# A change to a kernel

A Trainium2 kernel in Tile. Each change is traced through the code before it is run; then its result is given, and at the end why.

## The inputs

From the reference program:

~~~python
D_MODEL = 1024
BATCH = 1
SEQ = 512
DEPTH = 1
SB_HEADS = 16
SB_HEAD_DIM = 64
SB_WIDTH = SB_HEADS * SB_HEAD_DIM
RET_HEADS = 4
RET_QK_DIM = 256
RET_V_DIM = 2 * RET_QK_DIM
RET_QK_WIDTH = RET_HEADS * RET_QK_DIM
RET_V_WIDTH = RET_HEADS * RET_V_DIM
N_BRANCH = 2
BLOCK = 128
D_FF = -(-8 * D_MODEL // (3 * 256)) * 256
ROPE_BASE = 10000.0
EPS = 1e-6
N_MOD = 6
IN_SPLITS = (SB_WIDTH, 2 * SB_WIDTH, 3 * SB_WIDTH,
             3 * SB_WIDTH + RET_QK_WIDTH,
             3 * SB_WIDTH + 2 * RET_QK_WIDTH,
             3 * SB_WIDTH + 2 * RET_QK_WIDTH + RET_V_WIDTH,
             3 * SB_WIDTH + 2 * RET_QK_WIDTH + 2 * RET_V_WIDTH)
IN_WIDTH = 3 * SB_WIDTH + 2 * RET_QK_WIDTH + 2 * RET_V_WIDTH + N_BRANCH * D_MODEL
CHUNK = 64
D_MIX = D_MODEL
A_HEADS = 8
A_HEAD_DIM = 64
A_WIDTH = A_HEADS * A_HEAD_DIM
IDX_HEADS = 8
IDX_DIM = 32
TOPK_MAX = 256
B_HEADS = 4
B_KEY_DIM = 64
B_VAL_DIM = 128
B_WIDTH = B_HEADS * B_VAL_DIM
B_KEY_WIDTH = B_HEADS * B_KEY_DIM
def setup_inputs(seed=0):
    out = dict(first_inputs(seed))
    for name, value in second_inputs(seed + 1).items():
        if name != "x":
            out[name + "_2"] = value
    return out
def setup_inputs(seed=0):
    import zlib
    import numpy as np
    out = dict(_drawn_inputs(seed))
    spreads = {}
    factors = {'g_norm1': 2.819,
     'b_branch': 8.0,
     'g_norm2': 2.822,
     'b_gate_2': 8.0,
     'gla_norm_2': 6.794,
     'rel_bias_2': 3.732,
     'norm_ffn_2': 3.945,
     'norm_final_2': 2.834}
    for name, (base, spread) in spreads.items():
        noise = np.random.default_rng([zlib.crc32(name.encode()), seed]).standard_normal(out[name].shape)
        drawn = base * np.exp(spread * noise) if base else spread * noise
        out[name] = jnp.asarray(drawn.astype(out[name].dtype))
    for name, factor in factors.items():
        out[name] = (out[name] * factor).astype(out[name].dtype)
    return out
~~~

## The kernel

This version passes the check below. Parts that the changes do not touch are left out, as marked.

~~~python
from collections import deque
from contextlib import ExitStack, nullcontext
import numpy as np
import concourse.bass as bass
import concourse.tile as tile
from concourse import mybir
F32 = mybir.dt.float32
F32R = mybir.dt.float32r
BF16 = mybir.dt.bfloat16
U8 = mybir.dt.uint8
AF = mybir.ActivationFunctionType
ALU = mybir.AluOpType
PSUM = bass.MemoryType.PSUM
DRAM = bass.MemoryType.DRAM
T = 512
D = 1024
KD = D // 128
FF = 2816
KF = FF // 128
EPS = 1e-6
NEG = -1e30
C_COS, C_SIN, C_DEC, C_RST, C_ONEHOT = 0, 512, 1024, 3072, 3584
C_EYE, C_CHUNK, C_GLA = 3968, 4096, 4224
C_W = 4736
def constants():
    c = np.zeros((128, C_W), np.float32)
    p = np.arange(128)
    t = np.arange(T)
    inv = np.float32(10000.0) ** (-np.arange(0, 256, 2, dtype=np.float32) / np.float32(256))
    ang = inv[:, None] * t.astype(np.float32)[None, :]
    c[:, C_COS:C_COS + T] = np.cos(ang)
    c[:, C_SIN:C_SIN + T] = np.sin(ang)
    dist = t[None, :] - p[:, None]
    for h in range(4):
        lg = np.log(1.0 - 2.0 ** (-5.0 - h))
        c[:, C_DEC + h * T:C_DEC + (h + 1) * T] = np.where(dist >= 0, np.exp(np.maximum(dist, 0) * lg), 0.0) / 16.0
    c[:, C_RST:C_RST + T] = (t % 64 != 0)[None, :]
    i = np.arange(384)
    rel = np.where(i < 256, i - 128, i - 512)
    n = np.abs(rel)
    nf = np.maximum(n, 1).astype(np.float32)
    large = 8 + (np.log(nf / np.float32(8)) / np.float32(np.log(16.0)) * np.float32(8)).astype(np.int32)
    bucket = np.where(rel > 0, 16, 0) + np.where(n < 8, n, np.minimum(large, 15))
    c[0:32, C_ONEHOT:C_ONEHOT + 384] = bucket[None, :] == np.arange(32)[:, None]
    c[:, C_EYE:C_EYE + 128] = np.eye(128)
    c[:, C_CHUNK:C_CHUNK + 128] = np.where(p[None, :] // 64 <= p[:, None] // 64, 0.0, -NEG)
    blk = (p[:, None] // 64 == p[None, :] // 64) & (p[:, None] <= p[None, :])
    c[:, C_GLA:C_GLA + T] = np.tile(blk, (1, 4))
    return c
VECS = [("c", 8), ("b_ada", 48), ("g_norm1", 8), ("b_branch", 16), ("g_norm2", 8), ("g_final", 8),
        ("norm_mix_2", 8), ("gla_norm_2", 4), ("norm_ffn_2", 8), ("b_gate_2", 2)]
VOFF = {}
_o = 0
for _n, _k in VECS:
    VOFF[_n] = _o
    _o += _k
NVEC = _o
SLOTS = {"p": 32, "q": 36, "t": 12, "k": 3, "raw": 3, "wh": 3, "wl": 3}
STEP = 0.65
SB_FILL = (1.14, 1.12, 0.46)
T_FILL = (1.8, 2.35, 0.74)
G_FILL = 2.6
D_FILL = (1.2, 0.65, 0.84)
X_EARLY = 4
N_DIRECT = 2
class Feed:
    def __init__(self):
        self.q = deque()
        self.debt = 0.0
    def add(self, key, gen):
        self.q.append((key, gen))
    def step(self):
        key, gen = self.q[0]
        try:
            self.debt -= next(gen)
        except StopIteration:
            self.q.popleft()
    def fill(self, us):
        self.debt += us
        while self.debt > 0 and self.q:
            self.step()
        if not self.q:
            self.debt = 0.0
    def has(self, key):
        return any(k == key for k, _ in self.q)
    def need(self, key):
        while self.has(key):
            self.step()
        self.debt = max(self.debt, 0.0)
    def drain(self):
        while self.q:
            self.step()
        self.debt = 0.0
def run(gen):
    for _ in gen:
        pass
def build(tc, A, dump=None):
    nc = tc.nc
    with ExitStack() as es:
        P = es.enter_context(tc.tile_pool(name="sb", bufs=1))
        PS = es.enter_context(tc.tile_pool(name="ps", bufs=1, space=PSUM))
        DR = es.enter_context(tc.tile_pool(name="dr", bufs=1, space=DRAM))
        def new(tag, dt=F32):
            return P.tile([128, T], dt, tag=tag, name=tag, bufs=SLOTS[tag])
        def psum(tag):
            n = {"g": 3, "z": 2, "r": 2, "o": 1}[tag]
            return PS.tile([128, T], F32, tag=tag, name="ps_" + tag, bufs=n)
        def wtile(tag, shape, dt):
            return P.tile(shape, dt, tag=tag, name=tag, bufs=SLOTS[tag])
        def small(name, w, dt=F32, bufs=1):
            return P.tile([128, w], dt, tag=name, name=name, bufs=bufs)
        def f(x):
            return x.bitcast(F32)
        def show(name, tiles):
            if dump is not None:
                dump(nc, name, tiles)
        def split(src, hi, lo):
            nc.scalar.copy(hi, src)
            nc.vector.tensor_sub(lo, src, f(hi))
        def split_new(src, tag):
            hi = new(tag, F32R)
            lo = new(tag, F32R)
            split(src, hi, lo)
            return hi, lo
        def mm3(ps, lh, ll, rh, rl, start, stop):
            nc.tensor.matmul(ps, lh, rh, start=start, stop=False)
            nc.tensor.matmul(ps, lh, rl, start=False, stop=False)
            nc.tensor.matmul(ps, ll, rh, start=False, stop=stop)
        low_engine = {"e": nc.vector}
        def weights(w, k0, kn, c0, ncol):
            raw = wtile("raw", [128, kn, ncol], F32)
            nc.sync.dma_start(raw, w[k0 * 128:(k0 + kn) * 128, c0:c0 + ncol].rearrange("(k p) n -> p k n", p=128))
            wh = wtile("wh", [128, kn, ncol], F32R)
            wl = wtile("wl", [128, kn, ncol], F32R)
            nc.scalar.copy(wh, raw)
            low_engine["e"].tensor_tensor(out=wl, in0=raw, in1=f(wh), op=ALU.subtract)
            return wh, wl
        def ksteps(kt, step):
            return [(b, min(step, kt - b)) for b in range(0, kt, step)]
        def gemm(w, kt, c0, X, evac, n0=0, k0w=0, tag="g"):
            ps = [psum(tag) for _ in range(2)]
            for b, kn in ksteps(kt, 4):
                wh, wl = weights(w, k0w + b, kn, c0, 256)
                for n, i in ((n, i) for i in range(kn) for n in range(2)) if kt == 4 else \
                        ((n, i) for n in range(2) for i in range(kn)):
                    s, k = slice(n * 128, n * 128 + 128), b + i
                    mm3(ps[n], wh[:, i, s], wl[:, i, s], X[k][0], X[k][1], b + i == 0, b + i == kt - 1)
                    if b + i == kt - 1:
                        evac(n0 + n, ps[n])
                    yield STEP
        def gemm_tok(w, c0, X, evac):
            ps = [psum("g") for _ in range(2)]
            for k0 in (0, 4):
                wh, wl = weights(w, k0, 4, c0, 256)
                for t in range(4):
                    o = ps[t // 2][:, (t % 2) * 256:(t % 2) * 256 + 256]
                    ts = slice(t * 128, t * 128 + 128)
                    for i in range(4):
                        k = k0 + i
                        xh, xl = X[k]
                        nc.tensor.matmul(o, xh[:, ts], wh[:, i], start=k == 0 and t % 2 == 0, stop=False)
                        nc.tensor.matmul(o, xh[:, ts], wl[:, i], start=False, stop=False)
                        nc.tensor.matmul(o, xl[:, ts], wh[:, i], start=False, stop=k == KD - 1 and t % 2 == 1)
                        if k == KD - 1 and t % 2 == 1:
                            for u in (t - 1, t):
                                evac(u, ps[u // 2][:, (u % 2) * 256:(u % 2) * 256 + 256])
                        yield STEP / 2
        HS = (slice(0, 256), slice(256, 512))
        def gemm_halves(w, kt, c0, ncol, X, evac, mid=None, n0=0):
            step = 1024 // ncol
            nt = ncol // 128
            ws = [weights(w, b, kn, c0, ncol) for b, kn in ksteps(kt, step)]
            for hf in range(2):
                ps = [psum("gz"[hf]) for _ in range(nt)]
                for j, (b, kn) in enumerate(ksteps(kt, step)):
                    wh, wl = ws[j]
                    for n in range(nt):
                        s = slice(n * 128, n * 128 + 128)
                        for i in range(kn):
                            k = b + i
                            mm3(ps[n][:, 0:256], wh[:, i, s], wl[:, i, s], X[k][0][:, HS[hf]], X[k][1][:, HS[hf]],
                                k == 0, k == kt - 1)
                        if k == kt - 1:
                            evac(n0 + n, hf, ps[n][:, 0:256])
                if mid is not None:
                    mid(hf)
        def const(name, off, w, rows=128, eng=None):
            t = new("k")[:, 0:w] if name is None else small(name, w)
            (eng or nc.gpsimd).dma_start(t[0:rows], A["consts"][0:rows, off:off + w])
            return t
        warm = small("warm", 1)
        nc.vector.memset(warm, 0.0)
        nc.scalar.activation(warm, warm, AF.Sigmoid)
        eye = const("eye", C_EYE, 128, eng=nc.scalar)
        vrows = [new("k")[:, 0:128] for _ in range(2)]
        for i, (n, k) in enumerate(VECS):
            o = VOFF[n] - (0 if i < 3 else 64)
            nc.scalar.dma_start(vrows[i > 2][o:o + k], A[n].rearrange("(k p) -> k p", p=128))
        ones = small("ones", 1)
        nc.vector.memset(ones, 1.0)
        half = small("half", 16)
        nc.vector.memset(half, -0.5)
        def rsqrt_cols(out, src, n, scale):
            t = small("ms", 16, bufs=2)
            nc.vector.tensor_scalar(t[:, :n], src, scale, EPS, op0=ALU.mult, op1=ALU.add)
            nc.gpsimd.tensor_tensor(out=out, in0=t[:, :n], in1=half[:, :n], op=ALU.pow)
        def spread(ps, col, c0=0, n=4):
            for t in range(n):
                nc.tensor.matmul(ps[:, t * 128:t * 128 + 128], col[:, c0 + t:c0 + t + 1].to_broadcast([128, 128]), eye,
                                 start=True, stop=True)
        def colsum(ps, c0, srcs, n=4):
            for t in range(n):
                for i, s in enumerate(srcs):
                    nc.tensor.matmul(ps[:, c0 + t:c0 + t + 1], s[:, t * 128:t * 128 + 128], ones[:, 0:1],
                                     start=i == 0, stop=i == len(srcs) - 1)
        w_ada4 = A["w_ada"].rearrange("(k p) (g n) -> p k g n", p=128, n=D)
        def ada_load(k, k0):
            tag = "raw" if k0 == 0 or k % 2 == 0 else "q" if k == 1 else "wl"
            n = 2 if tag == "q" else 4
            rows = []
            for j in range(k0, k0 + 4, n):
                raw = (new(tag) if n == 2 else wtile(tag, [128, 1024], F32)).rearrange("p (k n) -> p k n", n=256)
                for g in range(2):
                    nc.sync.dma_start(raw[:, :, g * 128:g * 128 + 128], w_ada4[:, j:j + n, g, k * 128:(k + 1) * 128])
                rows += [raw[:, i] for i in range(n)]
            return rows
        xr = []
        first = ada_load(0, 0)
        for t in range(4):
            xt = wtile("wh" if t < 3 else "wl", [128, D], F32)
            nc.sync.dma_start(xt, A["x"][t * 128:(t + 1) * 128])
            xr.append(xt)
        cols = small("cols", NVEC)
        def vec_cols(b):
            n = (64, NVEC - 64)[b]
            ps = psum("o")
            nc.tensor.transpose(ps[:, 0:n], vrows[b][0:n], eye[0:n, 0:n])
            nc.vector.tensor_copy(cols[:, 64 * b:64 * b + n], ps[:, 0:n])
        vec_cols(0)
        def col(n, i):
            return cols[:, VOFF[n] + i:VOFF[n] + i + 1]
        cact = small("cact", 8)
        nc.scalar.activation(cact, cols[:, 0:8], AF.Sigmoid)
        nc.vector.tensor_mul(cact, cact, cols[:, 0:8])
        bsc1 = small("bsc1", 8)
        nc.vector.tensor_scalar(bsc1, cols[:, VOFF["b_ada"] + 8:VOFF["b_ada"] + 16], 1.0, None, op0=ALU.add)
        w_in = A["w_in"]
        mod = small("mod", 48)
        def ada_part(raws, acc):
            for k in range(KD):
                w, c = raws[k], cact[:, k:k + 1]
                if k == 0:
                    nc.vector.tensor_scalar(acc, w, c, None, op0=ALU.mult)
                else:
                    nc.vector.scalar_tensor_tensor(out=acc, in0=w, scalar=c, in1=acc, op0=ALU.mult, op1=ALU.add)
        def ada_total(acc):
            ps = psum("o")
            for i in range(2):
                nc.tensor.matmul(ps[:, i:i + 1], acc[:, i * 128:i * 128 + 128], ones[:, 0:1], start=True, stop=True)
            return ps
        def arrive(k):
            raws = (first if k == 0 else ada_load(k, 0)) + ada_load(k, 4)
            wr = [new("q"), new("q")]
            nc.sync.dma_start(wr[0], w_in[k * 128:(k + 1) * 128, 0:512])
            last = nc.sync.dma_start(wr[1][:, 0:256], w_in[k * 128:(k + 1) * 128, 1024:1280])
            acc = new("t")[:, 0:256]
            ada_part(raws, acc)
            return acc, wr, last
        coming = [arrive(0)]
        xT = []
        def x_turn(k):
            ps = psum("rrgggzzr"[k])
            for t in range(4):
                nc.tensor.transpose(ps[:, t * 128:t * 128 + 128], xr[t][:, k * 128:k * 128 + 128], eye)
            xk = new("p")
            nc.scalar.copy(xk, ps)
            xT.append(xk)
        for k in range(X_EARLY):
            x_turn(k)
        ss = small("ss", 4)
        for t in range(4):
            junk = wtile("wl", [128, D], F32)
            if t % 2 == 0:
                nc.scalar.activation(junk, xr[t], AF.Square, accum_out=ss[:, t:t + 1])
            else:
                nc.vector.tensor_tensor_reduce(out=junk, in0=xr[t], in1=xr[t], op0=ALU.mult, op1=ALU.add, scale=1.0,
                                               scalar=0.0, accum_out=ss[:, t:t + 1])
        rx = small("rx", 4)
        rsqrt_cols(rx, ss, 4, 1.0 / D)
        R0 = new("t")
        rps = psum("r")
        spread(rps, rx)
        nc.scalar.copy(R0, rps)
        for k in range(X_EARLY, KD):
            x_turn(k)
        pending = []
        def ada_finish():
            while pending:
                c, acc = pending.pop()
                ps = ada_total(acc)
                nc.vector.tensor_add(mod[:, c:c + 2], ps[:, 0:2], cols[:, VOFF["b_ada"] + c:VOFF["b_ada"] + c + 2])
        def ada_pair(c):
            raws = []
            for k0 in (0, 4):
                raw = wtile("raw", [128, 4, 256], F32)
                nc.sync.dma_start(raw, A["w_ada"][k0 * 128:k0 * 128 + 512, c * 128:c * 128 + 256]
                                  .rearrange("(k p) n -> p k n", p=128))
                raws += [raw[:, i] for i in range(4)]
            acc = small("adaacc", 256, bufs=2)
            ada_part(raws, acc)
            ada_finish()
            pending.append((c, acc))
        ada_left = list(range(16, 48, 2))
        def ada_next():
            if ada_left:
                ada_pair(ada_left.pop(0))
            else:
                ada_finish()
        def norm_mod(x, R, a, shift, out, sl=slice(0, T)):
            t = new("t")[:, sl]
            nc.vector.scalar_tensor_tensor(out=t, in0=x[:, sl], scalar=a, in1=R, op0=ALU.mult, op1=ALU.mult)
            hi, lo = out[0][:, sl], out[1][:, sl]
            if shift is None:
                split(t, hi, lo)
            else:
                nc.scalar.activation(hi, t, AF.Identity, bias=shift)
                nc.vector.scalar_tensor_tensor(out=lo, in0=t, scalar=shift, in1=f(hi), op0=ALU.add, op1=ALU.subtract)
        def pair(tag):
            return new(tag, F32R), new(tag, F32R)
        H = []
        a1 = small("a1", 8)
        acc = [psum("g") for _ in range(3)] + [psum("z") for _ in range(2)] + [psum("r")]
        def modulated(k):
            ps = ada_total(coming[k][0])
            nc.vector.tensor_add(mod[:, k:k + 1], ps[:, 0:1], col("b_ada", k))
            nc.vector.scalar_tensor_tensor(out=a1[:, k:k + 1], in0=ps[:, 1:2], scalar=bsc1[:, k:k + 1],
                                           in1=col("g_norm1", k), op0=ALU.add, op1=ALU.mult)
            H.append(pair("p"))
            if k < N_DIRECT:
                norm_mod(xT[k], R0, a1[:, k:k + 1], mod[:, k:k + 1], H[k])
                return
            t = new("t")
            nc.scalar.activation(t, xn[k], AF.Identity, scale=a1[:, k:k + 1], bias=mod[:, k:k + 1])
            split(t, *H[k])
        xn = {}
        ws = {}
        def w_split(k):
            wr = coming[k][1]
            wh = wtile("wh", [128, 1024], F32R)
            wl = wtile("wl", [128, 1024], F32R)
            for r, o, n in ((wr[0], 0, 512), (wr[1], 512, 256)):
                nc.scalar.copy(wh[:, o:o + n], r[:, 0:n])
                nc.gpsimd.tensor_tensor(out=wl[:, o:o + n], in0=r[:, 0:n], in1=f(wh[:, o:o + n]), op=ALU.subtract)
            ws[k] = wh, wl
        def x_norm(k):
            if k >= N_DIRECT:
                xn[k] = new("p")
                nc.gpsimd.tensor_tensor(out=xn[k], in0=xT[k], in1=R0, op=ALU.mult)
        x_norm(0)
        w_split(0)
        modulated(0)
        x_norm(1)
        coming.append(arrive(1))
        for k in range(KD):
            if k + 2 < KD:
                coming.append(arrive(k + 2))
                x_norm(k + 2)
            if k + 1 < KD:
                w_split(k + 1)
                modulated(k + 1)
            wh, wl = ws[k]
            for n, off in enumerate((0, 128, 512, 640, 256, 384)):
                s = slice(off, off + 128)
                mm3(acc[n], wh[:, s], wl[:, s], H[k][0], H[k][1], k == 0, k == KD - 1)
        last_load = coming[-1][2]
        vec_cols(1)
        show("hT", H)
        xspill = DR.tile([KD, 128, T], F32, name="xspill")
        with tc.issue_after(last_load.ins):
            for k in range(KD):
                nc.sync.dma_start(xspill[k], xT[k])
        def q_stack(ps, out, scale=1.0):
            for e in range(2):
                hr, lr = slice(64 * e, 64 * e + 64), slice(64 - 64 * e, 128 - 64 * e)
                t = new("q", F32R)
                nc.scalar.activation(t[hr], ps[hr], AF.Copy, scale=scale)
                nc.vector.scalar_tensor_tensor(out=t[lr], in0=ps[hr], scalar=scale, in1=f(t[hr]), op0=ALU.mult,
                                               op1=ALU.subtract)
                out.append(t)
        def k_stack(ps, out):
            lo = new("q", F32R)
            for e in range(2):
                hr, lr = slice(64 * e, 64 * e + 64), slice(64 - 64 * e, 128 - 64 * e)
                t = new("q", F32R)
                nc.scalar.copy(t[hr], ps[hr])
                nc.scalar.copy(t[lr], ps[hr])
                nc.vector.tensor_sub(lo[hr], ps[hr], f(t[hr]))
                out.append((t, lo))
        def scores(z, W, ts, qs, ks, h):
            r = slice(64 * (h % 2), 64 * (h % 2) + 64)
            nc.tensor.matmul(z[:, 0:W], qs[h][:, ts], ks[h][0][:, 0:W], start=True, stop=False)
            nc.tensor.matmul(z[:, 0:W], qs[h][r, ts], ks[h][1][r, 0:W], start=False, stop=True)
        def v_stack(tag):
            dst = [new(tag, F32R).rearrange("p (h d) -> p h d", d=128) for _ in range(4)]
            def ev(t, ps):
                p4 = ps.rearrange("p (h d) -> p h d", d=64)
                nc.scalar.copy(dst[t][:, :, 0:64], p4)
                nc.vector.tensor_sub(dst[t][:, :, 64:128], p4, f(dst[t][:, :, 0:64]))
            return dst, ev
        def turn(blocks, rhs, out):
            for j in range(4):
                W = (4 - j) * 128
                tp = psum("r")
                for i in range(j, 4):
                    o, src = tp[:, (i - j) * 128:(i - j) * 128 + 128], blocks[i][:, j * 128:j * 128 + 128]
                    if rhs is None:
                        nc.tensor.transpose(o, src, eye)
                    else:
                        nc.tensor.matmul(o, src, rhs[:, i * 128:i * 128 + 128], start=True, stop=True)
                ah, al = new("t", F32R), new("t", F32R)
                split(tp[:, 0:W], ah[:, 0:W], al[:, 0:W])
                out.append((ah, al))
                yield
        pairbuf = {}
        def weigh(at, vs, h, tag):
            o = psum("o")
            for j in range(4):
                W = (4 - j) * 128
                for p in ((0, 1) if j == 0 else (1, 0)):
                    w = 128 if p == 0 else 64
                    nc.tensor.matmul(o[0:w, j * 128:T], vs[j][:, h % 4, 0:w], at[j][p][:, 0:W],
                                     start=j == 0 and p == 0, stop=j == 3 and p == 0)
            if h % 2 == 0:
                pairbuf["s"] = new("t")
            s = pairbuf["s"]
            low = new("t")
            nc.scalar.copy(low[0:64], o[64:128])
            nc.vector.tensor_add(s[64 * (h % 2):64 * (h % 2) + 64], o[0:64], low[0:64])
            return split_new(s, tag) if h % 2 else None
        bg = Feed()
        low_engine["e"] = nc.vector
        qs, ks, vs = [], [], {}
        def ev_q(n, ps):
            q_stack(ps, qs)
        def ev_k(n, ps):
            k_stack(ps, ks)
        for n in (0, 1):
            ev_q(n, acc[n])
            ev_k(n, acc[2 + n])
        for n in (4, 5):
            ev_q(n, acc[n])
        for g in range(4):
            if g > 1:
                bg.add("qk%d" % g, gemm(w_in, KD, 256 * g, H, ev_q))
            if g > 0:
                bg.add("qk%d" % g, gemm(w_in, KD, 1024 + 256 * g, H, ev_k))
            def later(g=g):
                vs[g], ev = v_stack("q")
                yield from gemm_tok(w_in, 2048 + 256 * g, H, ev)
            bg.add("v%d" % g, later())
        def gates(c0, boff, tag, out):
            def ev(n, ps):
                out[n] = new(tag)
                nc.scalar.activation(out[n], ps, AF.Sigmoid, bias=col("b_branch", boff + n))
            for c in range(4):
                yield from gemm(w_in, KD, c0 + 256 * c, H, ev, n0=2 * c)
        gsb = {}
        bg.add("gsb", gates(9216, 0, "q", gsb))
        def sb_weights(h, out):
            for i in range(4):
                W = (i + 1) * 128
                ts = slice(i * 128, W)
                z = psum("z")
                scores(z, W, ts, qs, ks, h)
                nb = new("t")
                nc.scalar.activation(nb[:, 0:W], z[:, 0:W], AF.Sigmoid, scale=-0.125)
                a = new("q")
                nc.scalar.activation(a[:, 0:W], z[:, 0:W], AF.Sigmoid, scale=0.125)
                for x, fill in ((nb, 1.0), (a, 0.0)):
                    nc.gpsimd.affine_select(out=x[:, ts], in_=x[:, ts], pattern=[[-1, 128]], compare_op=ALU.is_gt,
                                            fill=fill, base=0, channel_multiplier=1)
                pr = new("t")
                nc.vector.tensor_tensor_scan(pr[:, 0:W - 1][:, ::-1], nb[:, 1:W][:, ::-1], nb[:, 1:W][:, ::-1], 1.0,
                                             op0=ALU.mult, op1=ALU.min)
                nc.vector.tensor_mul(a[:, 0:W - 1], a[:, 0:W - 1], pr[:, 0:W - 1])
                out.append(a)
                yield
        osb = []
        prev = None
        for h in range(17):
            cur = None
            if h < 16:
                bg.need("qk%d" % (h // 4))
                cur = []
                for _ in sb_weights(h, cur):
                    bg.fill(SB_FILL[0])
            if h > 0:
                at = []
                for _ in turn(prev, None, at):
                    bg.fill(SB_FILL[1])
                bg.need("v%d" % ((h - 1) // 4))
                bg.fill(SB_FILL[2])
                r = weigh(at, vs[(h - 1) // 4], h - 1, "p")
                if r is not None:
                    osb.append(r)
            prev = cur
        bg.drain()
        low_engine["e"] = nc.vector
        show("osb", osb)
        m1spill = DR.tile([KD, 128, T], F32, name="m1spill")
        def ev_sb(n, ps):
            m = new("t")
            nc.vector.tensor_mul(m, ps, gsb[n])
            nc.gpsimd.dma_start(m1spill[n], m)
        for c in range(4):
            run(gemm(A["w_proj_sb"], KD, 256 * c, osb, ev_sb, n0=2 * c))
        with tc.issue_after(last_load.ins):
            cos = const(None, C_COS, 512, eng=nc.sync)
            sin = const(None, C_SIN, 512, eng=nc.sync)
        P2 = {}
        def rotary(d):
            hold = {}
            def ev(n, ps):
                hold[n] = ps
                if n == 0:
                    return
                p1, p2 = hold[0], hold[1]
                a, b, c, e = new("t"), new("t"), new("t"), new("t")
                nc.vector.tensor_mul(a, p1, cos)
                nc.vector.tensor_mul(c, p1, sin)
                nc.vector.tensor_mul(b, p2, sin)
                nc.vector.tensor_mul(e, p2, cos)
                nc.gpsimd.tensor_tensor(out=a, in0=a, in1=b, op=ALU.subtract)
                nc.gpsimd.tensor_tensor(out=c, in0=c, in1=e, op=ALU.add)
                d[0] = split_new(a, "q")
                d[1] = split_new(c, "q")
            return ev
        def proj_ret(h, orr, last=None):
            for c in range(4):
                wh, wl = weights(A["w_proj_ret"], 4 * h, 4, 256 * c, 256)
                for m in range(2):
                    n = 2 * c + m
                    s = slice(m * 128, m * 128 + 128)
                    ps = psum("g")
                    for k in range(4):
                        mm3(ps, wh[:, k, s], wl[:, k, s], orr[k][0], orr[k][1], k == 0, k == 3)
                    if last is not None:
                        last(n, ps)
                    elif h == 0:
                        P2[n] = new("p")
                        nc.scalar.copy(P2[n], ps)
                    else:
                        nc.vector.tensor_add(P2[n], ps, P2[n])
        def ret_qk(h):
            rq, rk = {}, {}
            run(gemm(w_in, KD, 3072 + 256 * h, H, rotary(rq)))
            ada_next()
            run(gemm(w_in, KD, 4096 + 256 * h, H, rotary(rk)))
            return rq, rk
        rq, rk = ret_qk(0)
        for h in range(4):
            dec = const(None, C_DEC + h * T, T)
            vv = []
            for c in range(2):
                vt = [pair("p") for _ in range(2)]
                def ev_v(t, ps):
                    s = slice((t % 2) * 256, (t % 2) * 256 + 256)
                    split(ps, vt[t // 2][0][:, s], vt[t // 2][1][:, s])
                run(gemm_tok(w_in, 5120 + 512 * h + 256 * c, H, ev_v))
                vv.append(vt)
                if c == 0:
                    ada_next()
            sg = {}
            def ev_g(n, ps):
                s = new("t")
                nc.scalar.activation(s, ps, AF.Sigmoid)
                sg[n] = new("q")
                nc.vector.tensor_mul(sg[n], ps, s)
            sc = []
            for c in range(2):
                run(gemm(w_in, KD, 7168 + 512 * h + 256 * c, H, ev_g, n0=2 * c))
                if c == 0:
                    ada_next()
                    for j in range(4):
                        W = (4 - j) * 128
                        js = slice(j * 128, j * 128 + 128)
                        z = psum("z")
                        for n in range(2):
                            mm3(z[:, 0:W], rk[n][0][:, js], rk[n][1][:, js], rq[n][0][:, j * 128:T], rq[n][1][:, j * 128:T],
                                n == 0, n == 1)
                        s = new("t")
                        nc.vector.tensor_mul(s[:, 0:W], z[:, 0:W], dec[:, 0:W])
                        sh, sl = pair("q")
                        split(s[:, 0:W], sh[:, 0:W], sl[:, 0:W])
                        sc.append((sh, sl))
            of = []
            sq = None
            for e in range(4):
                o = psum("r")
                for j in range(4):
                    W = (4 - j) * 128
                    vh, vl = vv[e // 2][j // 2]
# ... lines 603 to 614 left out
            def ret_norm():
# ... lines 616 to 621 left out
                R = psum("o")
# ... lines 623 to 644 left out
        def ev_merge(n, ps):
            m1 = new("q")
            nc.sync.dma_start(m1, m1spill[n])
            nc.vector.tensor_add(P2[n], ps, P2[n])
            nc.vector.tensor_mul(P2[n], P2[n], gret[n])
            nc.vector.tensor_add(P2[n], P2[n], m1)
            merged[n] = split_new(P2[n], "q")
# ... lines 652 to 654 left out
        def joint(w, kt, X, x, gate, nstat, finish):
            part = [None] * len(nstat)
            tails = [[[] for _ in nstat] for _ in range(2)]
            def upd(n, ps, sl):
                if gate is None:
                    nc.vector.tensor_add(x[n][:, sl], ps, x[n][:, sl])
                else:
                    nc.vector.scalar_tensor_tensor(out=x[n][:, sl], in0=ps, scalar=mod[:, gate + n:gate + n + 1],
                                                   in1=x[n][:, sl], op0=ALU.mult, op1=ALU.add)
            def ev(n, ps):
                upd(n, ps, slice(0, T))
                for i, g in enumerate(nstat):
                    s = new("t")
                    nc.scalar.activation(s, x[n], AF.Square, scale=1.0 if g is None else col(g, n))
                    if part[i] is not None:
                        nc.gpsimd.tensor_tensor(out=s, in0=s, in1=part[i], op=ALU.add)
                    part[i] = s
            def ev_half(n, hf, ps):
                upd(n, ps, HS[hf])
                for i, g in enumerate(nstat):
                    s = new("t")[:, 0:256]
                    nc.scalar.activation(s, x[n][:, HS[hf]], AF.Square, scale=1.0 if g is None else col(g, n))
                    tails[hf][i].append(s)
            def mid(hf):
                st = psum("o")
                for i in range(len(nstat)):
                    colsum(st, 2 * i, [part[i][:, HS[hf]]] + tails[hf][i], 2)
                finish(hf, st)
# ... lines 683 to 688 left out
                def ev6(n, ps):
                    if n == 0:
                        ev(6, ps)
                run(gemm1(w, kt, 768, X, ev6))
                gemm_halves(w, kt, 896, 128, X, ev_half, mid, n0=7)
        def gemm1(w, kt, c0, X, evac):
            ps = psum("g")
            for b, kn in ksteps(kt, 8):
                wh, wl = weights(w, b, kn, c0, 128)
                for i in range(kn):
                    mm3(ps, wh[:, i], wl[:, i], X[b + i][0], X[b + i][1], b + i == 0, b + i == kt - 1)
                yield STEP * kn
            evac(0, ps)
        def rstd(st, c0, out, oc):
            rsqrt_cols(out[:, oc:oc + 2], st[:, c0:c0 + 2], 2, 1.0 / D)
# ... lines 704 to 712 left out
        def fin2(hf, st):
            rc = small("rc", 16, bufs=2)
            rstd(st, 0, rc, 0)
            R = psum("r")
            spread(R, rc, 0, 2)
            for k in range(KD):
                norm_mod(x2[k], R[:, 0:256], a2[:, k:k + 1], mod[:, 24 + k:25 + k], H2[k], HS[hf])
        joint(A["w_out"], KD, merged, x2, 16, [None], fin2)
        show("x2", x2)
        def ffn_hidden(w_a, ca, w_u, cu, X):
            hid = []
            for c in range(11):
                act = {}
                def ev_a(n, ps, sl=slice(0, T)):
                    s = new("t")
                    if n not in act:
                        act[n] = new("t")
                    nc.scalar.activation(s[:, sl], ps, AF.Sigmoid)
                    nc.vector.tensor_mul(act[n][:, sl], ps, s[:, sl])
                def ev_u(n, ps):
                    nc.vector.tensor_mul(act[n], ps, act[n])
                    i = len(hid)
                    hid.append(split_new(act[n], "p" if i < 4 else "q"))
# ... lines 736 to 746 left out
        yspill = DR.tile([KD, 128, T], F32, name="yspill")
        R1 = new("k")
        def fin3(hf, st):
# ... lines 750 to 757 left out
            R = psum("r")
# ... lines 759 to 769 left out
        def ev_qi(n, hf, ps):
            for e in range(4):
                h = 4 * n + e
                if qi[h] is None:
                    qi[h] = new("q", F32R)
                t, r = qi[h], slice(32 * e, 32 * e + 32)
                nc.scalar.copy(t[0:32, HS[hf]], ps[r])
                nc.scalar.copy(t[32:64, HS[hf]], ps[r])
                nc.vector.tensor_sub(t[64:96, HS[hf]], ps[r], f(t[0:32, HS[hf]]))
        gemm_halves(w2, KD, 1536, 256, H3, ev_qi)
        wps = psum("g")
        for k0 in (0, 4):
            raw = wtile("raw", [128, 4, 56], F32)
            nc.sync.dma_start(raw[:, :, 0:40], w2[k0 * 128:k0 * 128 + 512, 1792:1832]
                              .rearrange("(k p) n -> p k n", p=128))
            nc.sync.dma_start(raw[:, :, 40:56], w2[k0 * 128:k0 * 128 + 512, 2856:2872]
                              .rearrange("(k p) n -> p k n", p=128))
            wh = wtile("wh", [128, 4, 96], F32R)
            wl = wtile("wl", [128, 4, 96], F32R)
            nc.gpsimd.memset(f(wh), 0.0)
            nc.gpsimd.memset(f(wl), 0.0)
            split(raw[:, :, 0:40], wh[:, :, 0:40], wl[:, :, 0:40])
            split(raw[:, :, 40:56], wh[:, :, 64:80], wl[:, :, 64:80])
            for i in range(4):
                k = k0 + i
# ... lines 795 to 808 left out
        def index_scores(i):
            W = (i + 1) * 128
            ts = slice(i * 128, W)
            scr = new("q")
            masks[i] = scr
            for h in range(8):
                z = psum("zr"[h % 2])
                nc.tensor.matmul(z[:, 0:W], qi[h][0:96, ts], ki[0:96, 0:W], start=True, stop=True)
                d = new("t")
                nc.scalar.activation(d[:, 0:W], z[:, 0:W], AF.Relu)
# ... lines 819 to 824 left out
                yield 0.65
            nc.vector.tensor_sub(scr[:, ts], scr[:, ts], chunk)
        def topk_rounds(i, n):
            W = (i + 1) * 128
            scr = masks[i]
            for _ in range(n):
                m8 = small("m8", 8, bufs=2)
                tc.keep_in_program_order(nc.vector.max(out=m8, in_=scr[:, 0:W]))
                nc.vector.match_replace(out=scr[:, 0:W], in_to_replace=m8, in_values=scr[:, 0:W], imm_value=-3e38)
        def topk_end(i):
            W = (i + 1) * 128
            ts = slice(i * 128, W)
            scr = masks[i]
            nc.vector.tensor_scalar(scr[:, 0:W], scr[:, 0:W], -2e38, -NEG, op0=ALU.is_gt, op1=ALU.mult)
            nc.vector.tensor_add(scr[:, ts], scr[:, ts], chunk)
        def topk_steps():
            for _ in index_scores(3):
# ... lines 842 to 865 left out
        def ev_og(n, ps):
            s = new("t")
            nc.scalar.activation(s, ps, AF.Sigmoid)
            og[n] = new("q")
            nc.vector.scalar_tensor_tensor(out=og[n], in0=ps, scalar=col("gla_norm_2", n), in1=s, op0=ALU.mult,
                                           op1=ALU.mult)
        def plain(d):
            def ev(n, ps):
                d[n] = new("q")
                nc.scalar.copy(d[n], ps)
            return ev
        vb = []
        def vb_gemm(c):
            if c == 0:
                vb.extend(new("p") for _ in range(4))
            def ev(t, ps):
                nc.scalar.copy(vb[t][:, c * 256:c * 256 + 256], ps)
            yield from gemm_tok(w2, 2344 + 256 * c, H3, ev)
        def gla_gates(out):
# ... lines 885 to 888 left out
            for n in range(2):
                g = psum("o")
                nc.tensor.matmul(g, wgu[64:80, n * 128:n * 128 + 128], wig[64:80], start=True, stop=True)
                bg_ = col("b_gate_2", n)
                ab.append(new("t"))
# ... lines 894 to 927 left out
        def gla_turn(n):
            if n == 0:
                gl["kdT"] = [new("p"), new("p")]
            tp = psum("o")
            for t in range(4):
                nc.tensor.transpose(tp[:, t * 128:t * 128 + 128], kb[n][:, t * 128:t * 128 + 128], eye)
            for t in range(2):
                nc.vector.tensor_copy(gl["kdT"][t].rearrange("p (t c) -> p t c", t=2)[:, :, n * 128:n * 128 + 128],
                                      tp[:, t * 256:t * 256 + 256].rearrange("p (t c) -> p t c", t=2))
        def gla_state(n, c):
# ... lines 938 to 941 left out
            kv = psum("r")
            r = slice(64 * (c % 2), 64 * (c % 2) + 64)
            k0 = ((c // 2) % 2) * 256 + n * 128
            nc.tensor.matmul(kv[:, 0:256], kdT[c // 4][r, k0:k0 + 128], vb[c // 2][r, n * 256:n * 256 + 256],
                             start=True, stop=True)
            dst = st_n[c // 4][:, (c % 4) * 128:(c % 4) * 128 + 128]
            for hh in range(2):
                rr = slice(64 * hh, 64 * hh + 64)
                if c == 0:
                    nc.vector.tensor_copy(dst[rr], kv[rr, hh * 128:hh * 128 + 128])
# ... lines 952 to 955 left out
        def gla_inner(h):
            n, rr = h // 2, slice(64 * (h % 2), 64 * (h % 2) + 64)
            z = psum("r")
            for b in range(4):
                bs = slice(b * 128, b * 128 + 128)
                nc.tensor.matmul(z[:, bs], gl["k", n][rr, bs], qb[n][rr, bs], start=True, stop=True)
            at = new("q")
            nc.gpsimd.memset(at, 0.0)
            nc.vector.copy_predicated(at, gl["mask"], z)
            gl["at", h] = at
        def gla_out(h):
            n, rr = h // 2, slice(64 * (h % 2), 64 * (h % 2) + 64)
            at = gl["at", h]
            o = psum("r")
            for b in range(4):
                bs = slice(b * 128, b * 128 + 128)
                nc.tensor.matmul(o[:, bs], vb[b][:, h * 128:h * 128 + 128], at[:, bs], start=True, stop=False)
                for c in (2 * b, 2 * b + 1):
                    if c == 0:
                        continue
                    s = gl["S", n][(c - 1) // 4][rr, ((c - 1) % 4) * 128:((c - 1) % 4) * 128 + 128]
                    nc.tensor.matmul(o[:, c * 64:c * 64 + 64], s, qb[n][rr, c * 64:c * 64 + 64], start=False,
                                     stop=c == 2 * b + 1)
            oh = new("q")
# ... lines 980 to 989 left out
        def gla_norm(h):
            R = psum("o")
            spread(R, gl["r", h])
            oh = gl["o", h]
            nc.vector.tensor_mul(oh, oh, R)
            nc.gpsimd.tensor_tensor(out=oh, in0=oh, in1=og[h], op=ALU.mult)
            cat[4 + h] = split_new(oh, "q")
# ... lines 997 to 1027 left out
        gps = psum("o")
        nc.tensor.matmul(gps[0:8, 0:384], rel[0:32], onehot[0:32], start=True, stop=True)
        grow = new("t")[:, 0:384]
        nc.vector.tensor_scalar(grow[0:8], gps[0:8, 0:384], -1.0, None, op0=ALU.mult)
        gd = DR.tile([8, 384], F32, name="gd")
# ... lines 1033 to 1035 left out
        gt = DR.tile([8, 129, 384], F32, name="gt")
        nc.gpsimd.dma_start(gt, bass.AP(tensor=gd.tensor, offset=gd.offset, ap=[[384, 8], [0, 129], [1, 384]]))
        qa, ka, va = [], [], {}
        def va_gemm(c):
            va[c], ev = v_stack("p")
            yield from gemm_tok(w2, 1024 + 256 * c, H3, ev)
        def ev_qa(n, ps):
            q_stack(ps, qa, -0.125)
        def ev_ka(n, ps):
            k_stack(ps, ka)
# ... lines 1046 to 1056 left out
        def residual():
            for k in range(KD):
                xk = new("p")
                nc.sync.dma_start(xk, yspill[k])
                nc.vector.scalar_tensor_tensor(out=xk, in0=xk, scalar=col("g_final", k), in1=R1, op0=ALU.mult,
                                               op1=ALU.mult)
                x3.append(xk)
            def ev(n, ps):
                nc.vector.tensor_add(x3[n], ps, x3[n])
            late = [cat[4 + k] for k in range(4)]
            for c in range(4):
                yield from gemm(A["w_out_2"], 4, 256 * c, late, ev, n0=2 * c, k0w=4)
# ... lines 1069 to 1089 left out
        def dsa_weights(h, out, dgs):
            for i in range(4):
                W = (i + 1) * 128
                ts = slice(i * 128, W)
                mb = new("p")
                near = min(W, 256)
# ... lines 1096 to 1099 left out
                z = psum("z")
                scores(z, W, ts, qa, ka, h)
                st = small("smx", 4, bufs=4)
                mn, sm, rs = (st[:, c:c + 1] for c in range(3))
# ... lines 1104 to 1106 left out
                nc.vector.reciprocal(rs, sm)
                nc.scalar.activation(dgs[:, ts], eye, AF.Copy, scale=rs)
                out.append(mb)
                yield
# ... lines 1111 to 1131 left out
        def fin4(hf, st):
            rc = small("rc", 16, bufs=2)
            rstd(st, 0, rc, 0)
            R = psum("r")
            spread(R, rc, 0, 2)
            for k in range(KD):
                norm_mod(x3[k], R[:, 0:256], col("norm_ffn_2", k), None, H4[k], HS[hf])
# ... lines 1139 to 1147 left out
        for b in range(2):
            ps = [psum("g"), psum("g"), psum("g"), psum("o")] if b == 0 else \
                [psum("z"), psum("z"), psum("r"), psum("r")]
            for t in range(4):
                for k in range(4):
                    nc.tensor.matmul(ps[t][:, k * 128:k * 128 + 128], x3[4 * b + k][:, t * 128:t * 128 + 128], eye,
                                     start=k == 0, stop=False)
            held = []
            def products(t, k0, kn, wh, wl):
                ts = slice(t * 128, t * 128 + 128)
                for i in range(kn):
                    k = k0 + i
                    xh, xl = hid[k]
                    nc.tensor.matmul(ps[t], xh[:, ts], wh[:, i], start=False, stop=False)
                    nc.tensor.matmul(ps[t], xh[:, ts], wl[:, i], start=False, stop=False)
                    nc.tensor.matmul(ps[t], xl[:, ts], wh[:, i], start=False, stop=k == KF - 1)
            for k0, kn in ksteps(KF, 2):
                wh, wl = weights(A["w_ffn_down_2"], k0, kn, b * 512, 512)
# ... lines 1166 to 1190 left out
NAMES = ["x", "c", "w_ada", "b_ada", "g_norm1", "w_in", "b_branch", "w_proj_sb", "w_proj_ret", "w_out", "g_norm2",
         "w_ffn_in", "w_ffn_out", "g_final", "norm_mix_2", "w_in_2", "w_gate_up_2", "b_gate_2", "gla_norm_2",
         "w_out_2", "rel_bias_2", "norm_ffn_2", "w_ffn_gate_2", "w_ffn_up_2", "w_ffn_down_2", "norm_final_2"]
def layout(inputs):
    arrays = {}
    for n in NAMES:
        a = np.asarray(inputs[n])
        if n not in ("rel_bias_2", "g_final", "norm_final_2"):
            a = a[0]
        arrays["in_" + n] = np.ascontiguousarray(a)
    arrays["in_consts"] = constants()
    return arrays
def kernel(**inputs):
    import concourse.bacc as bacc
    from concourse.bass_utils import run_bass_kernel_spmd
    arrays = layout(inputs)
    nc = bacc.Bacc("TRN2", target_bir_lowering=False, num_devices=1)
    A = {n[3:]: nc.dram_tensor(n, a.shape, F32, kind="ExternalInput").ap() for n, a in arrays.items()}
    A["out"] = nc.dram_tensor("out", (T, D), F32, kind="ExternalOutput").ap()
    with tile.TileContext(nc) as tc:
        build(tc, A)
    r = run_bass_kernel_spmd(nc, [arrays], core_ids=[0])
    return r.results[0]["out"][None]
~~~

## The check

Each version is built for the chip and then run in the instruction-level simulator with its race detector on. The run must end, and the outputs must be finite and agree with the reference within bounds. A version can fail by a data race, a semaphore race, a deadlock, NaN or inf, wrong values, a read of memory that it has not written, or a refusal by the build. The simulator fills memory that was never written with NaN and refuses most reads of bytes that still belong to an earlier tile. Tile gives a tile its slot at its first write; tiles of one tag take their slots in the order in which the code first writes them, while other ready work may be reordered; a deadlock over slots is found when the kernel is built.

## Change 1, to the kernel above

~~~diff
--- before.py
+++ after.py
@@ -55,7 +55,7 @@
     VOFF[_n] = _o
     _o += _k
 NVEC = _o
-SLOTS = {"p": 32, "q": 36, "t": 12, "k": 3, "raw": 3, "wh": 3, "wl": 3}
+SLOTS = {"p": 32, "q": 24, "t": 12, "k": 3, "raw": 5, "wh": 2, "wl": 2}
 STEP = 0.65
 SB_FILL = (1.14, 1.12, 0.46)
 T_FILL = (1.8, 2.35, 0.74)
~~~

### Trace

1. The single hunk alters `SLOTS`. Tag `q` goes from 36 to 24 slots of [128, 512] fp32, `raw` from 3 to 5, and `wh` and `wl` from 3 to 2 each. No shape, index, PSUM tag or engine changes.

2. Space first. A `q` slot is 512 × 4 = 2048 bytes per partition, and a `raw`, `wh` or `wl` slot is 4096 bytes. The change is −12 × 2048 + 2 × 4096 − 4096 − 4096 = −24576 bytes. The total shrinks, so the allocator has room, and a space refusal is ruled out.

3. `raw` with 5 slots: every user takes tiles through `wtile("raw", ...)` in code order, and more slots only delay reuse. Early on, `first` takes one and the second half of `arrive(0)` takes another. No reader changes its tile. This part closes.

4. `wh` at its earliest use: `xt = wtile("wh" if t < 3 else "wl", [128, D], F32)`, followed by `nc.sync.dma_start(xt, ...)`. The tiles xr[0], xr[1] and xr[2] are all tag `wh`, and xr[3] is `wl`. With 2 slots, t=0 takes slot 0 and t=1 takes slot 1. At t=2 the DMA is the first write of xr[2] and needs the release of xr[0] or xr[1]; slots come free only after a tile's last accessor.

5. Who reads xr[0] last? `x_turn(k)` runs k = 0..7, and each one transposes `xr[t][:, k * 128:...]` for t = 0..3. The ScalarE Square also reads xr[0], and needs nothing else from xr[2]. So xr[0] is freed only after `x_turn(7)` has done its t=0 transpose. xr[1] is likewise freed only after the t=1 transpose of `x_turn(7)`.

6. Could the scheduler run the t=0 and t=1 transposes of all eight turns ahead of any t=2 transpose, and so free a slot? The PSUM tags are `"rrgggzzr"[k]`. Tag `r` has 2 banks: turn 0 takes the first and turn 1 the second. Next in code order on `r` comes `rps`, then turn 7. Turn 7's first write therefore needs earlier `r` tiles released, and at least one of turn 0 and turn 1 must be complete before even `rps` gets a bank.

7. Release of turn 0's bank follows `nc.scalar.copy(xk, ps)`, which reads all four column blocks, including the one written from xr[2]. The same holds for turn 1. The chain is then: xr[2]'s load waits for xr[0] or xr[1]; each waits for `x_turn(7)`; that waits for an `r` bank; the bank waits for turn 0 or 1 to finish; both read xr[2]. This is a closed cycle on any order of ready work.

8. A second link strengthens it: `spread(rps, rx)` needs `ss`, whose column 2 comes from Square of xr[2]. `rps` precedes turn 7 on tag `r`, so that route needs xr[2] too. Nothing breaks the cycle.

9. `wl` with 2 slots: xr[3] takes one. The `junk` tiles for t = 0..3 rotate in the other, each dead after its square, and they can progress. In the later main loop `w_split` holds `ws[k]` and `ws[k+1]`, which is two pairs, `ws[k]` being released after the mm3 calls of trip k. That fits two slots: `w_split(2)` in trip 1 follows the products of trip 0.

10. `gemm_halves` keeps all of `ws` for two halves. For kt=8, ncol=256 there are two steps, which fit. For kt=22, ncol=128 `ksteps(22, 8)` would give three pairs, more than two. The call inside `joint` for that depth is partly left out, so it is not counted.

11. `q` at 24: `hid.append(split_new(act[n], "p" if i < 4 else "q"))` over 22 hidden blocks would put 18 pairs, 36 tiles, in `q`. In the last loop `b in range(2)`, `products` reads `hid[k]` for all k up to `KF - 1` in both passes, so tile 4 stays live while tile 21 must be written. 36 exceeds 24, and that would lock as well. The call's surrounding lines are left out, but this printed reading matches the old count of 36.

12. Weighing: races and values are not reached. The first fault met is the `wh` cycle among the x loads, certain on every schedule and visible when slots are assigned at build; the `q` shortage comes behind it. The forecast is a deadlock found by the build.

Verdict before the run: it deadlocks (chance of passing: 1 in 100).

### Result

The version deadlocked.

~~~text
DeadlockException: Deadlock detected!
Tile wh_91 (needed by I-92, InstDMACopy from kernel.py::231) is waiting for a slot of tag 'wh' (without tag= or offset=, a tile's tag is its name) of pool 'sb' (bufs=2); all of that tag's slots are held by wh_87, wh_89.
Tile raw_358 (needed by I-359, InstDMACopy from kernel.py::224) is waiting for a slot of tag 'raw' (without tag= or offset=, a tile's tag is its name) of pool 'sb' (bufs=5); all of that tag's slots are held by raw_221, raw_243, raw_246, raw_299, raw_355.
Tile k_3884 (needed by I-3885, InstDMACopy from kernel.py::189) is waiting for a slot of tag 'k' (without tag= or offset=, a tile's tag is its name) of pool 'sb' (bufs=3); all of that tag's slots are held by k_3707, k_3709, k_69.
If the tiles on a line above must be live at the same time, raise bufs= for their tag or give some of them another tag.
  line 1210, in kernel: with tile.TileContext(nc) as tc:
~~~

## Trying a fix

Steps 4 to 7 found it: `wh_91`, needed by I-92, is `xr[2]`, and `wh_87` and `wh_89` are `xr[0]` and `xr[1]` under bufs=2. The `raw` and `k` lines likely follow. Steps 10 and 11 name two further shortages, mended here too.

~~~diff
--- before.py
+++ after.py
@@ -56,5 +56,5 @@
     _o += _k
 NVEC = _o
-SLOTS = {"p": 32, "q": 24, "t": 12, "k": 3, "raw": 5, "wh": 2, "wl": 2}
+SLOTS = {"p": 32, "q": 36, "t": 12, "k": 3, "raw": 5, "wh": 2, "wl": 2}
 STEP = 0.65
 SB_FILL = (1.14, 1.12, 0.46)
@@ -128,11 +128,12 @@
             nc.tensor.matmul(ps, ll, rh, start=False, stop=stop)
         low_engine = {"e": nc.vector}
+        hi_tags = deque(("wh", "wl"))
         def weights(w, k0, kn, c0, ncol):
-            raw = wtile("raw", [128, kn, ncol], F32)
-            nc.sync.dma_start(raw, w[k0 * 128:(k0 + kn) * 128, c0:c0 + ncol].rearrange("(k p) n -> p k n", p=128))
-            wh = wtile("wh", [128, kn, ncol], F32R)
-            wl = wtile("wl", [128, kn, ncol], F32R)
-            nc.scalar.copy(wh, raw)
-            low_engine["e"].tensor_tensor(out=wl, in0=raw, in1=f(wh), op=ALU.subtract)
+            wl = wtile("raw", [128, kn, ncol], F32R)
+            nc.sync.dma_start(f(wl), w[k0 * 128:(k0 + kn) * 128, c0:c0 + ncol].rearrange("(k p) n -> p k n", p=128))
+            wh = wtile(hi_tags[0], [128, kn, ncol], F32R)
+            hi_tags.rotate(1)
+            nc.scalar.copy(wh, f(wl))
+            low_engine["e"].tensor_tensor(out=wl, in0=f(wl), in1=f(wh), op=ALU.subtract)
             return wh, wl
         def ksteps(kt, step):
@@ -228,5 +229,5 @@
         first = ada_load(0, 0)
         for t in range(4):
-            xt = wtile("wh" if t < 3 else "wl", [128, D], F32)
+            xt = wtile(("wh", "wh", "raw", "wl")[t], [128, D], F32)
             nc.sync.dma_start(xt, A["x"][t * 128:(t + 1) * 128])
             xr.append(xt)
~~~

`xr[2]` moves to `raw`, so two `wh` slots hold the other rows. `weights` keeps its low part in `raw` and alternates its high part over `wh` and `wl`, so three live pairs fit. Restoring 36 `q` slots gives the hidden blocks room. The slot total equals the original's. The risks are the in-place subtraction through an F32 view and the left-out users of these tags; a pass is likelier than not. Chance of passing: 80 in 100.

The patched version was refused by the build.

~~~text
DOES NOT COMPILE: [INTERNAL_ERROR] [NCC_INLA001] Unhandled exception with message: === BIR verification failed ===
Reason: Instruction output is consumed by FP32r matmult I-712 but is not rounded to FP32r
Instruction: I-707
Opcode: DMACopy
Instruction Source: (DMACopy: I-707)Source Kernel "kernel:"File "kernel.py",line 133
Output index: 0
Argument AP:
Access Pattern: [[1024,128],[256,4],[1,256]]
Offset: 0
Memory Location: {raw_706}@SB<0,31488>(128x4096)#Internal DebugInfo: <raw_706||[128, 4, 256]>
[cut]
~~~

### A second try, on top of the first

The first deadlock no longer shows, but the first patch fell short in `weights`. The message, cut at its end, has matmult I-712 consume the output of DMACopy I-707, which is not rounded to FP32r. I-707 writes `raw_706`, a 128x4096 location. That location is the tile `wl` taken from `raw`: `nc.sync.dma_start(f(wl), ...)` fills it with plain F32, and the subtraction then rounds into the same tile. The build judges each writer of the matmul's tile, so the later overwrite does not excuse the DMA. A repair must give the staged data and the rounded low part two tiles. Both can come from `raw`: three live low parts and one staging tile need four of its five slots. The high parts keep alternating over `wh` and `wl`, so the space total is unchanged.

~~~diff
--- before.py
+++ after.py
@@ -130,10 +130,11 @@
         hi_tags = deque(("wh", "wl"))
         def weights(w, k0, kn, c0, ncol):
-            wl = wtile("raw", [128, kn, ncol], F32R)
-            nc.sync.dma_start(f(wl), w[k0 * 128:(k0 + kn) * 128, c0:c0 + ncol].rearrange("(k p) n -> p k n", p=128))
+            raw = wtile("raw", [128, kn, ncol], F32)
+            nc.sync.dma_start(raw, w[k0 * 128:(k0 + kn) * 128, c0:c0 + ncol].rearrange("(k p) n -> p k n", p=128))
             wh = wtile(hi_tags[0], [128, kn, ncol], F32R)
             hi_tags.rotate(1)
-            nc.scalar.copy(wh, f(wl))
-            low_engine["e"].tensor_tensor(out=wl, in0=f(wl), in1=f(wh), op=ALU.subtract)
+            wl = wtile("raw", [128, kn, ncol], F32R)
+            nc.scalar.copy(wh, raw)
+            low_engine["e"].tensor_tensor(out=wl, in0=raw, in1=f(wh), op=ALU.subtract)
             return wh, wl
         def ksteps(kt, step):
~~~

The DMA now writes an F32 tile that only the copy and the subtraction read. Each matmul operand is written by a ScalarE or VectorE instruction with F32R output, as in the passing kernel. The new load is on `raw`: staging and low parts share five slots, and three live pairs plus one staging tile need four. Left-out code that holds more raw tiles could still lock, which is unlikely. Chance of passing: 88 in 100.

The patched version passed the check.

The deadlock and the FP32r refusal are gone; not run on a chip. A cure: `raw`, `wh` and `wl` keep the change's counts; its `q` cut is given up, and with it the 24576 bytes that the change saved. The hunks ran only together; three live pairs guesses at a left-out call. Three overstatements: the two `wh` slots hold `xr[0]` and `xr[1]`, while `xr[3]` stays in `wl`; `nc.gpsimd.memset(f(wh), 0.0)` is an F32 writer that passes, though the products of its tile are left out, so not every writer seems to be judged alike; `w_split` writes `wl` on GpSimd, beyond "ScalarE or VectorE".

## Why change 1 failed

The deciding rule is that a tile keeps its slot until its last accessor is done and a tag has `bufs` slots; it comes from the message and Tile's slot allocation. Before the change, three `wh` slots held `xr[0]`, `xr[1]` and `xr[2]` at once, so none of these three loads waited for a slot.

The first try added a fault of its own: here the build refuses the FP32r matmul I-712, whose operand tile the DMA I-707 has filled with unrounded data. That comes from the refusal.

On a chip. The build stops while the instructions are being ordered, so no program exists and nothing reaches a chip.

The trace in hindsight. The forecast was right. Steps 4 to 8 decided it: the message shows the `wh` wait, the links through tag `r` are read from the code, and the patched version agrees.

Step 9 leaves out that `ada_load` also takes `wl` for k = 3, 5, 7; that tile dies after `ada_part`, so two slots serve in turn. The patched version ran this loop with two `wl` slots and passed. That the `junk` tiles can progress holds for their `wl` slots only: in the failing version the square for t=2 reads `xr[2]`, which never loads.

The `q` shortage of step 11 is a second fault by count: 18 pairs make 36 tiles against 24. No run tested it alone, and the patched version has 36 slots. Steps 10 and 11 lean on call sites that are left out; the result does not settle them.

To carry over. When a change lowers a tag's `bufs`, count every user of that tag, borrowed setup tiles included, and follow the last reader of each live tile: if, for every slot of the tag, that reader waits, by data or through other slots, on the tile still to be written, the build deadlocks.
